# A change to a kernel

A Trainium2 kernel in Tile. Each change is traced through the code before it is run; then its result is given, and at the end why.

## The inputs

From the reference program:

~~~python
D_MODEL = 1024
BATCH = 1
SEQ = 256
DEPTH = 1
CHUNK = 64
D_MIX = 2 * D_MODEL
SSD_WIDTH = D_MIX // 2
SSD_HEAD_DIM = 64
SSD_HEADS = SSD_WIDTH // SSD_HEAD_DIM
SSD_GROUPS = 2
SSD_HPG = SSD_HEADS // SSD_GROUPS
SSD_STATE = 128
SSD_CONV = 4
SSD_CONV_CH = SSD_WIDTH + 2 * SSD_GROUPS * SSD_STATE
SC_WIDTH = D_MIX - SSD_WIDTH
SC_GROUP_DIM = 64
SC_GROUPS = SC_WIDTH // SC_GROUP_DIM
SC_CONV = 3
IN_COLS = SSD_WIDTH + SSD_CONV_CH + SSD_HEADS + 3 * SC_WIDTH
N_EXPERT_GROUPS = 4
EXPERTS_PER_GROUP = 8
N_EXPERTS = N_EXPERT_GROUPS * EXPERTS_PER_GROUP
TOP_K_IN_GROUP = 2
D_FF_EXPERT = D_MODEL // 2
EXPERT_BLOCK = 128
EPS = 1e-6
DEPTH_2 = 4
N_MIXERS = 3
N_FOX_LAYERS = (DEPTH_2 + 2) // 3
N_GLA_LAYERS = (DEPTH_2 + 1) // 3
N_GDN_LAYERS = DEPTH_2 // 3
RMS_EPS = 1e-6
FOX_HEADS = 8
FOX_HEAD_DIM = D_MODEL // FOX_HEADS
FOX_WIDTH = FOX_HEADS * FOX_HEAD_DIM
FOX_BLOCK = 128
FOX_FGATE_BIAS = 3.0
FOX_IN_DIM = 4 * FOX_WIDTH + FOX_HEADS
GLA_HEADS = 4
GLA_RANK = 16
def setup_inputs(seed=0):
    out = dict(first_inputs(seed))
    for name, value in second_inputs(seed + 1).items():
        if name != "x":
            out[name + "_2"] = value
    return out
def setup_inputs(seed=0):
    import zlib
    import numpy as np
    out = dict(_drawn_inputs(seed))
    spreads = {}
    factors = {'fox_q_gain_2': 8.0, 'fox_k_gain_2': 8.0, 'gla_o_gain_2': 4.555, 'gdn_o_gain_2': 5.685}
    for name, (base, spread) in spreads.items():
        noise = np.random.default_rng([zlib.crc32(name.encode()), seed]).standard_normal(out[name].shape)
        drawn = base * np.exp(spread * noise) if base else spread * noise
        out[name] = jnp.asarray(drawn.astype(out[name].dtype))
    for name, factor in factors.items():
        out[name] = (out[name] * factor).astype(out[name].dtype)
    return out
~~~

## The kernel

This version passes the check below. Parts that the changes do not touch are left out, as marked.

~~~python
from contextlib import ExitStack, nullcontext
import concourse.bass as bass
import concourse.tile as tile
from concourse import mybir
from concourse.bass import ds
from concourse._compat import with_exitstack
F32 = mybir.dt.float32
F32R = mybir.dt.float32r
BF16 = mybir.dt.bfloat16
I32 = mybir.dt.int32
AF = mybir.ActivationFunctionType
OP = mybir.AluOpType
AX = mybir.AxisListType
PSUM = bass.MemoryType.PSUM
P = 128
T = 256
D = 1024
KC = D // P
WIDE = T + 16
EPS = 1e-6
NEG = -1.0e30
class Env:
    def __init__(s, ctx, tc, ring=6):
        s.tc, s.nc, s.nring = tc, tc.nc, ring
        pool = lambda name, bufs, **kw: ctx.enter_context(tc.tile_pool(name=name, bufs=bufs, **kw))
# ... lines 26 to 37 stand in the diff
        nc = s.nc
        s.ident = s.const.tile([P, P], F32, name="ident")
        nc.gpsimd.memset(s.ident, 0.0)
        nc.gpsimd.affine_select(s.ident, s.ident, pattern=[[-1, P]], compare_op=OP.not_equal, fill=1.0,
                                base=0, channel_multiplier=1)
        s.ones = s.const.tile([P, P], F32, name="ones")
# ... lines 44 to 63 left out
    def load_rows(s, aps, name, **kw):
        nc = s.nc
        rows = s.tmp.tile([P, P], F32, name="rows", **(kw or dict(tag="junk", bufs=1)))
        at = 0
# ... lines 68 to 72 left out
        pt = s.ps.tile([P, 512], F32, name="ps")
# ... lines 74 to 91 left out
    def softplus(s, out, x, shape):
# ... lines 93 to 98 left out
        nc.scalar.activation(e, e, AF.Exp, scale=-1.0)
# ... lines 100 to 109 left out
    def bcast_rows(s, out, cols):
        nc = s.nc
        n = cols.shape[1]
        pt = s.ps.tile([P, 512], F32, name="ps")
        for j in range(n):
            nc.tensor.transpose(pt[:, j * P:(j + 1) * P], cols[:, j:j + 1].to_broadcast([P, P]), s.ident)
        nc.scalar.copy(out, pt[:, :n * P])
        return out
    def norm_begin(s):
        st = Env.__new__(Env)
        st.x = s.parts()
# ... lines 121 to 127 stand in the diff
        nc.vector.scalar_tensor_tensor(out[:, 1], x, g, out[:, 0], op0=OP.mult, op1=OP.subtract)
    def square_acc(s, acc, x, first):
        nc = s.nc
        if first:
            nc.scalar.activation(acc, x, AF.Square)
# ... lines 133 to 142 left out
        pt = s.ps.tile([P, 512], F32, name="ps")
# ... lines 144 to 149 left out
    def rstd_of(s, pt, width, n, name, pool=None):
# ... lines 151 to 157 left out
        pt = s.sums_tm(st.acc)
# ... lines 159 to 169 left out
        pt = s.pd.tile([P, 512], F32, name="pd")
# ... lines 171 to 175 left out
    def load_unit(s, W, r0, c0, n):
        out = []
        rows = D if n <= WIDE else D // 2
        for r in range(r0, r0 + D, rows):
            raw = s.ring.tile([P, KC * WIDE], F32, name="w")
            v = raw[:, :rows // P * n].rearrange("p (k c) -> p k c", k=rows // P)
            s.nc.sync.dma_start(v, W[r:r + rows, c0:c0 + n].rearrange("(k p) c -> p k c", p=P))
            out.append(v)
# ... lines 184 to 186 left out
    def split_unit(s, vs):
        nc = s.nc
        wh, wl = [], []
        for v in vs:
            n = v.shape[2]
            m = 4 if n <= WIDE else 2
            for k in range(0, v.shape[1], m):
                h = s.split.tile([P, 4 * WIDE], F32R, name="wh")[:, :m * n].rearrange("p (k c) -> p k c", k=m)
                l = s.split.tile([P, 4 * WIDE], F32R, name="wl")[:, :m * n].rearrange("p (k c) -> p k c", k=m)
                nc.scalar.copy(h, v[:, k:k + m])
                nc.vector.tensor_tensor(l, v[:, k:k + m], h, OP.subtract)
                wh += [h[:, i] for i in range(m)]
                wl += [l[:, i] for i in range(m)]
        return wh, wl
# ... lines 201 to 210 left out
    def dense(s, W, r0, c0, n, x, acc=None, start=True, stop=True, order=range(KC)):
        nc = s.nc
        wh, wl = s.take(W, r0, c0, n)
        if acc is None:
            acc = s.pd.tile([P, 2, T], F32, name="pd")
        for at, k in enumerate(order):
            for c in range(n // P):
                cs = slice(c * P, (c + 1) * P)
                for i, (w, p) in enumerate(((wh, 0), (wh, 1), (wl, 0))):
                    nc.tensor.matmul(acc[:, c], w[k][:, cs], x[:, k, p], start=start and c == 0 and at == 0 and i == 0,
                                     stop=stop and at == KC - 1 and i == 2, skip_group_check=True)
        s.ahead()
        return acc
    def dense_tm(s, W, c0, x, n=2 * T, order=range(KC), apart=False):
        nc = s.nc
        wh, wl = s.take(W, 0, c0, n)
# ... lines 227 to 234 left out
        for k, j in steps:
            ts = slice(j * P, (j + 1) * P)
            for i, (w, p) in enumerate(((wh, 0), (wh, 1), (wl, 0))):
# ... lines 238 to 241 left out
    def silu2(s, out, x, shape, name="th"):
        t = s.tmp.tile(shape, F32, name=name)
        s.nc.scalar.activation(t, x, AF.Tanh, scale=0.5)
        s.nc.vector.scalar_tensor_tensor(out, t, 1.0, x, op0=OP.add, op1=OP.mult)
        return out
    def cum_rows(s, ac, n, name):
        nc = s.nc
        cc = s.tmp.tile([P, 2, 64], F32, name="cc", tag="junk", bufs=1)
# ... lines 250 to 252 left out
        pt = s.ps.tile([P, 512], F32, name="ps")
# ... lines 254 to 256 left out
        hi = s.tmp.tile([64, T], F32R, tag="E", name="cum_hi")
# ... lines 258 to 262 left out
    def decay(s, h, rows, bias, out=None):
        nc = s.nc
        pe = s.ps.tile([P, 512], F32, name="ps")
        nc.tensor.matmul(pe[:, :384], s.pickr[:, h:h + 1].to_broadcast([64, P]), rows, start=True, stop=False,
# ... lines 267 to 269 left out
        E = None if out else s.tmp.tile([P, 384], F32, name="E")
# ... lines 271 to 274 left out
    def conv_silu(s, out, pq, rb2, w, b=None, after=None):
        nc = s.nc
        xp = s.pad
        with s.tc.issue_after(after) if after else nullcontext():
            nc.vector.tensor_tensor(xp[:, :, 4:], pq, rb2, OP.mult)
        cv = s.tmp.tile([P, 2, T], F32, name="cv")
        for i in range(2):
            if b is None:
                nc.scalar.activation(cv[:, i], xp[:, i, 4:], AF.Copy, scale=w(i, 3))
            else:
                nc.scalar.activation(cv[:, i], xp[:, i, 4:], AF.Identity, scale=w(i, 3), bias=b(i))
            for j in range(3):
                nc.vector.scalar_tensor_tensor(cv[:, i], xp[:, i, 1 + j:1 + j + T], w(i, j), cv[:, i],
                                               op0=OP.mult, op1=OP.add)
        t = s.tmp.tile([P, 2, T], F32, name="th")
        nc.scalar.activation(t, cv, AF.Tanh)
        out = cv if out is None else out
        nc.vector.scalar_tensor_tensor(out, t, 1.0, cv, op0=OP.add, op1=OP.mult)
        return out
def mixer(s, I, st, hT, cols, bc, later):
    nc = s.nc
    W = I["w_in"][0]
    rb = st.rb
    rb2 = rb[:, None, :].to_broadcast([P, 2, T])
    H, CB = 16, 384
    pdt = s.dense(W, 0, 2560, P, st.x)
    dtc = s.tmp.tile([16, T], F32, tag="E", name="dtc")
    nc.vector.tensor_tensor(dtc, pdt[:16, 0], rb[:16], OP.mult)
    pt = s.ps.tile([P, 512], F32, name="ps")
# ... lines 304 to 306 left out
    nc.vector.tensor_tensor(dtx, pt[:, :32].rearrange("p (j h) -> p j h", j=2),
                            bc["dt_bias"][:, None, :].to_broadcast([P, 2, H]), OP.add)
# ... lines 309 to 313 left out
    nc.vector.scalar_tensor_tensor(adt, dt, -1.0, an[:, None, :].to_broadcast([P, 2, H]), op0=OP.mult, op1=OP.mult)
    pt = s.ps.tile([P, 512], F32, name="ps")
# ... lines 316 to 324 left out
    xbc = s.act.tile([P, 12, T], F32, name="xbc")
    def xbc_pair(u):
        pq = s.dense(W, 0, 1024 + 256 * u, T, st.x)
        s.conv_silu(xbc[:, 2 * u:2 * u + 2], pq, rb2,
# ... lines 329 to 331 left out
    cbt = s.act.tile([P, 2, CB], F32, tag="b4a", name="cbt")
    for g in range(2):
        B, C = xbc[:, 8 + g], xbc[:, 10 + g]
        pt = s.ps.tile([P, 512], F32, name="ps")
# ... lines 336 to 341 left out
    for u in range(4):
        xbc_pair(u)
        pt = s.ps.tile([P, 512], F32, name="ps")
        for j in range(2):
            for i in range(2):
                nc.tensor.transpose(pt[:, (2 * j + i) * P:(2 * j + i + 1) * P], xbc[:, 2 * u + i, j * P:(j + 1) * P], s.ident)
        nc.vector.tensor_tensor(
            xdt[:, :, u * 256:(u + 1) * 256].rearrange("p j (h e) -> p j h e", h=4),
            pt.rearrange("p (j h e) -> p j h e", j=2, h=4),
            dt[:, :, 4 * u:4 * u + 4][:, :, :, None].to_broadcast([P, 2, 4, 64]), OP.mult)
        for c in (2 * u, 2 * u + 1):
            py = s.ps.tile([P, 512], F32, name="ps")
            for o in range(2):
                h = 2 * c + o
                E = s.decay(h, rows, lambda i: eb[:, 16 * i + h:16 * i + h + 1])
                M = s.tmp.tile([P, CB], F32, name="M")
                nc.vector.tensor_tensor(M, E, cbt[:, h // 8], OP.mult)
                half = slice(64 * o, 64 * o + 64)
                hs = slice(64 * h, 64 * h + 64)
                nc.tensor.matmul(py[half, :P], xdt[:, 0, hs], M[:, :P], start=True, stop=True)
                nc.tensor.matmul(py[half, P:T], xdt[:, 1, hs], M[:, P:T], start=True, stop=False)
                nc.tensor.matmul(py[half, P:T], xdt[:, 0, hs], M[:, T:], start=False, stop=True)
            nc.vector.scalar_tensor_tensor(y[:, c], xbc[:, c], bc["d_skip"][:, c:c + 1], py[:, :T], op0=OP.mult, op1=OP.add)
# ... lines 365 to 368 left out
    for u in range(4):
        pc = s.dense(W, 0, 3600 + 256 * u, T, st.x)
        cs_ = s.tmp.tile([P, 2, T], F32, name="cv")
        nc.vector.tensor_tensor(cs_, pc, rbsq[:, None, :].to_broadcast([P, 2, T]), OP.mult)
        pv = s.dense(W, 0, 4624 + 256 * u, T, st.x)
        xp = s.pad
        nc.vector.tensor_tensor(xp[:, :, 4:], pv, cs_, OP.mult)
        cv = s.tmp.tile([P, 2, T], F32, name="cv")
        for i in range(2):
            c = 2 * u + i
            nc.scalar.activation(cv[:, i], xp[:, i, 4:], AF.Copy, scale=sw[:, 16 + c:17 + c])
            for j in range(2):
                nc.vector.scalar_tensor_tensor(cv[:, i], xp[:, i, 2 + j:2 + j + T], sw[:, 8 * j + c:8 * j + c + 1],
                                               cv[:, i], op0=OP.mult, op1=OP.add)
        nc.vector.tensor_tensor(cv, cv, rb2, OP.mult)
        pb = s.dense(W, 0, 2576 + 256 * u, T, st.x)
        sc = s.tmp.tile([P, 2, T], F32, name="th")
        nc.vector.tensor_tensor(sc, pb, cv, OP.mult)
        sq = s.tmp.tile([P, 2, T], F32, name="sq")
        nc.scalar.activation(sq, sc, AF.Square)
        pt = s.ps.tile([P, 512], F32, name="ps")
# ... lines 390 to 397 left out
        nc.vector.tensor_copy(rx, r[:, :, None].to_broadcast([P, 8, 64]))
        pt = s.ps.tile([P, 512], F32, name="ps")
# ... lines 400 to 409 left out
    for g in range(2):
        acc = s.tmp.tile([P, 2, T], F32, tag="q", name="sqacc")
        for u in (2 * g, 2 * g + 1):
            pz = s.dense(W, 0, 256 * u, T, st.x)
            z = s.tmp.tile([P, 2, T], F32, name="cv")
            nc.vector.tensor_tensor(z, pz, rb2, OP.mult)
            s.silu2(z, z, [P, 2, T])
            nc.vector.scalar_tensor_tensor(y[:, 2 * u:2 * u + 2], z, 0.5, y[:, 2 * u:2 * u + 2], op0=OP.mult, op1=OP.mult)
            s.square_acc(acc, y[:, 2 * u:2 * u + 2], u == 2 * g)
        pt = s.sums_tm(acc)
# ... lines 420 to 431 left out
def load_x(s, I):
    nc = s.nc
    xt = s.act.tile([P, 2, D], F32, name="xdt")
    src = I["x"][0].rearrange("(j p) c -> p j c", p=P)
    for c in range(2):
        cs = slice(512 * c, 512 * c + 512)
        nc.sync.dma_start(xt[:, :, cs], src[:, :, cs])
    return xt
def norm_x(s, st, xt, mix, hT):
    nc = s.nc
    pts = []
    for u in range(4):
        pt = s.ps.tile([P, 512], F32, name="ps")
        for i in range(2):
            for j in range(2):
                nc.tensor.transpose(pt[:, (2 * i + j) * P:(2 * i + j + 1) * P],
                                    xt[:, j, (2 * u + i) * P:(2 * u + i + 1) * P], s.ident)
        pts.append(pt.rearrange("p (i t) -> p i t", i=2))
    ss = s.tmp.tile([P, 4], F32, name="ss")
    junk = s.tmp.tile([P, 512], F32, name="sq")
    def squares(c):
        for j in range(2):
            nc.scalar.activation(junk, xt[:, j, 512 * c:512 * c + 512], AF.Square, accum_out=ss[:, 2 * c + j:2 * c + j + 1])
# ... lines 455 to 495 left out
NE, NG, EPG, CAP, F = 32, 4, 8, 32, 512
def moe_consts(s, I, norm):
    nc = s.nc
    s.wr = s.const.tile([P, KC, NG + NE], F32, name="wr")
    nc.gpsimd.dma_start(s.wr[:, :, :NG], I["w_router_group"][0].rearrange("(k p) g -> p k g", p=P))
    for g in range(NG):
        nc.gpsimd.dma_start(s.wr[:, :, NG + EPG * g:NG + EPG * (g + 1)],
                            I["w_router_expert"][0, g].rearrange("(k p) e -> p k e", p=P))
    nc.gpsimd.tensor_tensor(s.wr, s.wr, norm[:, :, None].to_broadcast([P, KC, NG + NE]), OP.mult)
    s.norm8 = s.const.tile([P, KC], F32, name="norm8")
    nc.gpsimd.dma_start(s.norm8, I["norm_ffn"][0].rearrange("(p k) -> p k", k=KC))
    s.earlier = {}
    for n in (NG, EPG):
# ... lines 509 to 511 left out
    s.before = s.const.tile([P, P], BF16, name="before")
    nc.gpsimd.memset(s.before, 1.0)
    nc.gpsimd.affine_select(s.before, s.before, pattern=[[1, P]], compare_op=OP.is_gt, fill=0.0,
                            base=0, channel_multiplier=-1)
    s.onesb = s.const.tile([P, P], BF16, name="onesb")
    nc.gpsimd.memset(s.onesb, 1.0)
    s.slot = s.const.tile([P, CAP], F32, name="slot")
    nc.gpsimd.iota(s.slot, pattern=[[1, CAP]], base=-1000, channel_multiplier=0, allow_small_or_imprecise_dtypes=True)
def rank_of(s, v, name):
    nc = s.nc
    _, m, n = v.shape
    gt = s.tmp.tile([P, m, n, n], BF16, name=name + "_gt", tag="kk", bufs=1)
    eq = s.tmp.tile([P, m, n, n], BF16, name=name + "_eq", tag="qkp", bufs=1)
    vi = v[:, :, :, None].to_broadcast([P, m, n, n])
    vj = v[:, :, None, :].to_broadcast([P, m, n, n])
    nc.vector.tensor_tensor(eq, vj, vi, OP.is_equal)
    nc.vector.tensor_tensor(eq, eq, s.earlier[n][:, None].to_broadcast([P, m, n, n]), OP.mult)
    nc.vector.tensor_tensor(gt, vj, vi, OP.is_gt)
    nc.vector.tensor_tensor(gt, gt, eq, OP.add)
    r = s.tmp.tile([P, m, n], F32, name=name + "_rank", bufs=1)
    nc.vector.tensor_reduce(r, gt, AX.X, OP.add)
    return r
def route_begin(s):
    st = Env.__new__(Env)
    st.acc = s.tmp.tile([P, 2, T], F32, tag="q", name="sqacc")
    st.hn = s.act.tile([P, 2, KC, P], F32, tag="xdt", name="hn")
    st.logits = s.ps.tile([P, 512], F32, name="ps")
    return st
def route_pair(s, st, u, h):
    nc = s.nc
    n = NG + NE
    pt = s.ps.tile([P, 512], F32, name="ps")
# ... lines 544 to 551 left out
    for j in range(2):
        nc.scalar.copy(st.hn[:, j, :, 32 * u:32 * u + 32], pt[:, j * T:(j + 1) * T].rearrange("p (q k) -> p k q", k=KC))
# ... lines 554 to 558 left out
        pt = s.sums_tm(st.acc, sq)
        s.keep_warm(s.sums.ins, 16)
        st.r = s.rstd_of(pt[:, :2], D, 2, "rstd_moe", s.act)
def route(s, st):
    nc = s.nc
    el = s.tmp.tile([P, 2, NG, EPG], F32, name="logits", bufs=1)
    gl = s.tmp.tile([P, 2, NG], F32, name="glogits", bufs=1)
    L = st.logits[:, :2 * (NG + NE)].rearrange("p (j n) -> p j n", j=2)
    nc.vector.tensor_copy(gl, L[:, :, :NG])
    nc.vector.tensor_copy(el.rearrange("p j g e -> p j (g e)"), L[:, :, NG:])
    small = lambda n, name: s.tmp.tile([P, 2, n], F32, name=name, bufs=1)
# ... lines 570 to 585 stand in the diff
    nc.tensor.matmul(pt[:, :NE], s.before, cb[:, 0], start=True, stop=True)
    nc.tensor.matmul(pt[:, NE:2 * NE], s.before, cb[:, 1], start=True, stop=False)
    done = nc.tensor.matmul(pt[:, NE:2 * NE], s.onesb, cb[:, 0], start=False, stop=True)
    s.keep_warm(done.ins, 12)
    chosen = first_two("chosen", F32)
    pos = s.act.tile([P, 2, NE], F32, name="pos")
    nc.vector.scalar_tensor_tensor(pos, chosen, -1000.0, pt[:, :2 * NE].rearrange("p (j e) -> p j e", j=2),
# ... lines 593 to 599 stand in the diff
    nc.vector.tensor_tensor(ge, gl, gm.to_broadcast([P, 2, NG]), OP.subtract)
    for j in range(2):
        nc.scalar.activation(ge[:, j], ge[:, j], AF.Exp, scale=r[:, j:j + 1])
    gw = small(1, "gw")
    nc.vector.tensor_reduce(gw, ge, AX.X, OP.add)
    nc.vector.reciprocal(gw, gw)
    one, val = [], []
    for i in range(2):
        o = small(EPG, f"one{i}")
        nc.vector.tensor_scalar(o, rk, float(i), None, op0=OP.is_equal)
        m = small(EPG, "esm")
        nc.vector.tensor_tensor(m, es, o, OP.mult)
        v = small(1, f"val{i}")
        nc.vector.tensor_reduce(v, m, AX.X, OP.add)
        one.append(o)
        val.append(v)
    w1 = small(1, "w1")
    nc.vector.tensor_tensor(w1, val[1], val[0], OP.subtract)
    for j in range(2):
        nc.scalar.activation(w1[:, j], w1[:, j], AF.Exp, scale=r[:, j:j + 1])
    w0 = small(1, "w0")
# ... lines 621 to 624 left out
    g2 = small(EPG, "g2")
    nc.vector.tensor_tensor(g2, one[0], w0.to_broadcast([P, 2, EPG]), OP.mult)
    g3 = small(EPG, "g3")
    nc.vector.tensor_tensor(g3, one[1], w1.to_broadcast([P, 2, EPG]), OP.mult)
    nc.vector.tensor_tensor(g2, g2, g3, OP.add)
    gates = s.act.tile([P, 2, NE], F32, name="gates")
    nc.vector.tensor_tensor(gates.rearrange("p j (g e) -> p j g e", g=NG), gb,
                            g2[:, :, None, :].to_broadcast([P, 2, NG, EPG]), OP.mult)
    yield gates
    over = s.act.tile([P, 2, NE], F32, name="over")
    nc.vector.tensor_scalar(over, pos, float(CAP - 1000), None, op0=OP.is_ge)
    nc.vector.tensor_tensor(over, over, chosen, OP.mult)
    ob = s.tmp.tile([P, 2, NE], BF16, name="over_b", bufs=1)
    nc.vector.tensor_copy(ob, over)
    pt = s.ps.tile([P, 512], F32, name="ps")
# ... lines 640 to 643 left out
    tot = s.tmp.tile([P, 1], F32, name="over_sum", bufs=1)
    nc.vector.tensor_reduce(tot, pt[:, :NE], AX.X, OP.add)
    nc.vector.tensor_copy(cnt[:, NE:], tot)
    nc.vector.tensor_tensor(over, over, gates, OP.mult)
    yield over, cnt
class Stream:
    def __init__(s, env, half, other):
        s.e, s.n = env, 0
        def slot(pool, *tags):
# ... lines 653 to 674 stand in the diff
        out = []
        for h, t in enumerate(tiles):
            t = t.rearrange("p (a b) -> p a b", a=a)
            for k in range(0, a, step):
                s.e.nc.sync.dma_start(t[:, k:k + step], src[:, h * a + k:h * a + k + step])
            out += [t[:, k] for k in range(a)]
        return out
def overflow(s, I, hn, r, g, hT, over, cnt):
# ... lines 683 to 688 left out
    with s.tc.If(total > 0):
        with s.tc.For_i(0, NE, 1) as e:
            here = nc.values_load(cnt[0:1, ds(e, 1)], min_val=0, max_val=T)
            with s.tc.If(here > 0):
                pick = s.tmp.tile([P, NE], F32, name="ov_pick", bufs=1)
                nc.vector.tensor_scalar(pick, e0, now, None, op0=OP.is_equal)
                gate = s.tmp.tile([P, 2], F32, name="ov_gate", bufs=1)
                for j in range(2):
                    m = s.tmp.tile([P, NE], F32, name="ov_m", bufs=1)
                    nc.vector.tensor_tensor(m, pick, over[:, j], OP.mult)
                    nc.vector.tensor_reduce(gate[:, j:j + 1], m, AX.X, OP.add)
# ... lines 700 to 705 left out
                for c in range(KC):
                    pt = s.ps.tile([P, 512], F32, name="ps")
                    for j in range(2):
                        nc.tensor.transpose(pt[:, j * P:(j + 1) * P], hn[:, j, c], s.ident)
                    x = s.tmp.tile([P, T], F32, tag="E", name="ov_x")
                    nc.scalar.activation(x, pt[:, :T], AF.Copy, scale=g[:, c:c + 1])
                    for i, (tag, name) in enumerate((("cv", "w_gate"), ("th", "w_up"))):
                        w = load(tag, name, c, slice(0, 512))
                        for j in range(2):
                            nc.tensor.matmul(pts[2 * i + j], x[:, j * P:(j + 1) * P], w, start=c == 0, stop=c == KC - 1)
                ats = []
                for j in range(2):
                    x = s.tmp.tile([P, F], F32, tag="q", name="ov_g")
                    nc.vector.tensor_scalar(x, pts[j], r[:, j:j + 1], None, op0=OP.mult)
                    t = s.tmp.tile([P, F], F32, tag="sq", name="ov_t")
                    nc.scalar.activation(t, x, AF.Tanh, scale=0.5)
# ... lines 722 to 724 left out
                    pt = s.ps.tile([P, 512], F32, name="ps")
# ... lines 726 to 729 left out
                    ats.append(at)
                pts = [s.ps.tile([P, 512], F32, name="ps") for _ in range(4)]
                for f in range(4):
                    for h, tag in enumerate(("cv", "th")):
# ... lines 734 to 737 left out
                                                 w[:, c * P:(c + 1) * P], ats[j][:, f], start=f == 0 and c % 2 == 0 and j == 0,
                                                 stop=f == 3, skip_group_check=True)
                for u in range(4):
                    nc.vector.tensor_tensor(hT[:, 2 * u:2 * u + 2], hT[:, 2 * u:2 * u + 2],
                                            pts[u].rearrange("p (i t) -> p i t", i=2), OP.add)
# ... lines 743 to 749 stand in the diff
        a = 4 if name != "w_down" else 2
        return stream.load(I[name][0, e].rearrange("(p n) c -> p n c", p=P)[:, a * i:a * (i + 1)],
                           name == "w_down" and 4 * i + e >= 4 + NE - 1)
    order = [(name, e, i) for q in range(NE // 4) for name in ("w_gate", "w_up", "w_down") for i in range(2)
             for e in range(4 * q, 4 * q + 4)]
    order.insert(len(stream.first) - 1, order.pop(7))
    w = {}
    def ahead(q):
        for key in order[len(w):24 * (q + 1) + len(stream.cycle) - 1]:
            w[key] = load(*key)
    steps = route(s, rt)
    pos, r = next(steps), rt.r
    gates = None
    hn = rt.hn
    for q in range(NE // 4):
        s1 = s.tmp.tile([P, 2, 4, CAP], F32, name="E")
# ... lines 766 to 774 stand in the diff
            for c in range(4):
                for j in range(2):
                    nc.tensor.matmul(pt[:, c * P:(c + 1) * P], hn[:, j, 4 * h + c], sl[:, j], start=j == 0, stop=j == 1)
            for c in range(4):
                nc.scalar.activation(xt[:, 4 * h + c], pt[:, c * P:(c + 1) * P], AF.Copy, scale=g[:, 4 * h + c:4 * h + c + 1])
        gather(0)
        if q:
            gather(1)
        gates = next(steps) if q == 0 else gates
        gs = s.tmp.tile([P, 2, P], F32, name="rstd_b")
        nc.vector.tensor_tensor(gs.rearrange("p j (e c) -> p j e c", e=4), s1,
                                gates[:, :, 4 * q:4 * q + 4][:, :, :, None].to_broadcast([P, 2, 4, CAP]), OP.mult)
        pt = s.ps.tile([P, 512], F32, name="ps")
        for j in range(2):
            nc.tensor.transpose(pt[:, j * P:(j + 1) * P], gs[:, j], s.ident)
        gst = s.tmp.tile([P, T], F32, tag=("kk", "qkp")[q % 2], name="gst", bufs=1)
        nc.vector.tensor_copy(gst, pt[:, :T])
        ahead(q)
        if q == 2:
            overflow(s, I, hn, r, g, hT, *next(steps))
        def four(name):
            out = s.pd.tile([P, 512], F32, name="pd")
            for k in range(KC):
                for j in range(4):
                    mm = nc.tensor.matmul(out[32 * j:32 * j + 32], xt[:, k, 32 * j:32 * j + 32], w[name, 4 * q + j, k // 4][k % 4],
                                          start=k == 0, stop=k == KC - 1, tile_position=(0, 32 * j), skip_group_check=True)
                if q == 0 and k == 3 and name == "w_gate":
                    with s.tc.issue_after(mm.ins):
# ... lines 803 to 811 stand in the diff
        at = s.tmp.tile([P, 4, P], F32, name="sq")
        nc.scalar.copy(at, pt.rearrange("p (f t) -> p f t", f=4))
        ys = [s.tmp.tile([P, 512], F32, tag=tag, name="ys") for tag in "qk"]
        py = [s.pd.tile([P, 512], F32, name="pd") for _ in range(2)]
        for f in range(4):
            for h in range(2):
# ... lines 818 to 826 left out
            pt = s.ps.tile([P, 512], F32, name="ps")
# ... lines 828 to 834 left out
def second_cols(s, I):
# ... lines 836 to 845 left out
    qk = s.const.tile([P, 2], F32, name="fox_qk")
    nc.vector.scalar_tensor_tensor(qk, A[:, 104:106], float(P) ** -0.5, A[:, 106:108], op0=OP.mult, op1=OP.mult)
    cols["fox_qk"] = qk
# ... lines 849 to 875 left out
    s.above = s.const.tile([P, P // 2], F32, name="above")
    nc.gpsimd.memset(s.above, 0.0)
    nc.gpsimd.affine_select(s.above, s.above, pattern=[[-2, P // 2]], compare_op=OP.not_equal, fill=1.0, base=0,
                            channel_multiplier=1)
# ... lines 880 to 883 left out
def gate_z(s, st, zs, c0, pz):
# ... lines 885 to 887 left out
    t = s.tmp.tile([P, 512], F32, name="th") if n == T else None
    for j in range(2):
        tj = t[:, j * T:(j + 1) * T] if n == T else s.tmp.tile([P, 512], F32, name="th")
        nc.scalar.activation(tj, pz[j][:, :n], AF.Tanh, scale=st.rh[:, j:j + 1])
# ... lines 892 to 894 left out
    pt = s.ps.tile([P, 512], F32, name="ps")
# ... lines 896 to 898 left out
    pt = pt.rearrange("p (i t) -> p i t", i=2)
# ... lines 900 to 906 left out
def project(s, Wo, o, hT, order=range(KC)):
# ... lines 908 to 912 left out
def fox(s, I, idx, st, hT, cols, then=None, result=None):
    nc = s.nc
    W = I["fox_w_in_2"][idx]
# ... lines 916 to 918 left out
    zs = s.ring.tile([P, 2, D], F32, tag="w", name="zs")
# ... lines 920 to 928 left out
    def forget():
        pt = s.ps.tile([P, 512], F32, name="ps")
# ... lines 931 to 933 left out
        cc = s.tmp.tile([P, 2, P], F32, name="M")
# ... lines 935 to 939 left out
        pt = s.ps.tile([P, 512], F32, name="ps")
# ... lines 941 to 943 left out
        cr = s.tmp.tile([P, T], F32R, tag="kk", name="cr", bufs=1)
        nc.scalar.copy(cr, ct)
        cl = s.tmp.tile([P, T], F32R, tag="qkp", name="cl", bufs=1)
# ... lines 947 to 953 left out
        one = lambda n: s.ones[:n, None, :].to_broadcast([n, 2, P])
        pin = s.tc.keep_in_program_order
        pin(nc.scalar.copy(keys[64:].rearrange("p (j t) -> p j t", j=2), s.ones[64:, None, :].to_broadcast([64, 2, P])))
        pin(nc.scalar.copy(base[:64].rearrange("p (j t) -> p j t", j=2), one(64)))
        return keys, base
    def values(u):
        pv = tm(2048 + 512 * u)
        for j in range(2):
            nc.scalar.activation(v[:, j, 512 * u:512 * u + 512], pv[j], AF.Copy, scale=r[:, j:j + 1])
    n4, qk, E, PT, f = {}, {}, {}, {}, {}
    def normed(u, w):
        ss = s.tmp.tile([P, 2, 4], F32, name="ss")
        junk = s.tmp.tile([P, P], F32, name="junk", bufs=1)
        pq = tm(1024 * w + 512 * u)
        for j in range(2):
            for i in range(4):
                nc.scalar.activation(junk, pq[j][:, i * P:(i + 1) * P], AF.Square, scale=r[:, j:j + 1],
                                     accum_out=ss[:, j, i:i + 1])
        g = s.rstd_of(ss.rearrange("p j i -> p (j i)"), P, 8, "fq").rearrange("p (j i) -> p j i", j=2)
        nc.vector.tensor_tensor(g, g, r[:, :, None].to_broadcast([P, 2, 4]), OP.mult)
        yield
        for j in range(2):
            n = n4[w, j] = s.tmp.tile([P, 4, P], F32, name="cv")
            nc.vector.tensor_tensor(n, pq[j].rearrange("p (i d) -> p i d", i=4), g[:, j, :, None].to_broadcast([P, 4, P]), OP.mult)
    def turn(u, w):
        for o in range(2):
            pt = s.ps.tile([P, 512], F32, name="ps")
# ... lines 981 to 983 left out
            q = qk[2 * u + o, w] = s.tmp.tile([P, 2, T], F32, name="qk"[w])
            pt = pt.rearrange("p (i t) -> p i t", i=2)
            if w == 0:
                nc.scalar.activation(q, pt, AF.Copy, scale=cols["fox_qk"][:, idx:idx + 1])
# ... lines 988 to 990 left out
    def logits(u):
        for i in range(2):
            h = 2 * u + i
            q, k = qk[u, 0][:, i], qk[u, 1][:, i]
            lc = s.tmp.tile([P, T], F32R, tag=("kk", "qkp")[i], name="lc", bufs=1)
            nc.gpsimd.tensor_scalar(lc, base, s.pick[:, h:h + 1], None, op0=OP.mult)
            pl = s.ps.tile([P, 512], F32, name="ps")
# ... lines 998 to 1004 left out
            e = E[h] = s.tmp.tile([P, 384], F32, name="E")
            sm = s.tmp.tile([P, 2], F32, name="sm")
            for j, cs in enumerate(halves):
                nc.vector.tensor_reduce(m[:, j:j + 1], pl[:, cs], AX.X, OP.max, negate=True)
# ... lines 1009 to 1012 left out
    def flip(u):
        for h in (2 * u, 2 * u + 1):
            pt = s.ps.tile([P, 512], F32, name="ps")
            for a in range(3):
                nc.tensor.transpose(pt[:, a * P:(a + 1) * P], E[h][:, a * P:(a + 1) * P], s.ident)
            PT[h] = s.tmp.tile([P, 384], F32, name="M")
            nc.scalar.copy(PT[h], pt[:, :384])
    def attend(u):
        for h in (2 * u, 2 * u + 1):
            hs = slice(h * P, (h + 1) * P)
            po = s.ps.tile([P, 512], F32, name="ps")
# ... lines 1024 to 1026 left out
            for j in range(2):
                nc.scalar.activation(og[:, j, hs], po[:, j * P:(j + 1) * P], AF.Copy, scale=f[h][:, j:j + 1])
# ... lines 1029 to 1077 left out
def gla(s, I, st, hT, cols):
    nc = s.nc
    W = I["gla_w_in_2"][0]
# ... lines 1081 to 1084 left out
    zs = s.ring.tile([P, 2, D], F32, tag="w", name="zs")
    S = s.act.tile([P, 3, 4, 256], F32, tag="xbc", name="S")
    at = s.act.tile([P, 4, 2, P], F32, tag="b4b", name="at")
    kdt = s.act.tile([P, 2, 512], F32, tag="b4a", name="kdt")
# ... lines 1089 to 1094 left out
    first = s.dense_tm(W, 1024, st.x)
    gt = s.tmp.tile([P, 2, 32], F32, name="gt", bufs=1)
# ... lines 1097 to 1100 left out
    def values(u):
        pv = s.dense_tm(W, 1024 + 512 * u, st.x) if u else first
        for j in range(2):
            nc.scalar.activation(v[:, j, 512 * u:512 * u + 512], pv[j], AF.Copy, scale=r[:, j:j + 1])
    values(0)
    pt = s.ps.tile([P, 512], F32, name="ps")
    for j in range(2):
# ... lines 1108 to 1114 stand in the diff
        pt = s.ps.tile([P, 512], F32, name="ps")
        nc.tensor.matmul(pt, gl[:, j * P:(j + 1) * P], wg, start=True, stop=True)
        e = s.tmp.tile([P, 512], F32, tag="cv", name="e")
        nc.scalar.activation(e, pt, AF.Abs)
        nc.scalar.activation(e, e, AF.Exp, scale=-1.0)
        pts.append(pt)
        es.append(e)
    for j in range(2):
        nc.scalar.activation(es[j], es[j], AF.Ln, bias=1.0)
        nc.vector.scalar_tensor_tensor(la[:, j], pts[j], 0.0, es[j], op0=OP.min, op1=OP.subtract)
    values(1)
    qd, ki, kd = four[:, 0], four[:, 1], four[:, 3]
# ... lines 1127 to 1129 left out
    rb2 = rb[:, None, :].to_broadcast([P, 2, T])
    for u in range(2):
        pt = s.ps.tile([P, 512], F32, name="ps")
# ... lines 1133 to 1142 left out
        d = s.tmp.tile([P, 2, T], F32, name="th")
        nc.vector.tensor_tensor(d.rearrange("p i (n l) -> p i n l", n=4), bcc[:, :, :, 63:].to_broadcast([P, 2, 4, 64]), bcc,
# ... lines 1145 to 1147 left out
        nc.scalar.activation(ki[:, us], bc, AF.Exp, scale=-1.0)
        nc.vector.tensor_copy(dec[:, us], qd[:, us].rearrange("p i (n l) -> p i n l", n=4)[:, :, :, 63])
        nc.vector.tensor_tensor(qd[:, us], qd[:, us], rbq[:, None, :].to_broadcast([P, 2, T]), OP.mult)
# ... lines 1151 to 1159 left out
    def intra(u):
        us = slice(2 * u, 2 * u + 2)
        pt = s.ps.tile([P, 512], F32, name="ps")
# ... lines 1163 to 1166 left out
        pt = s.ps.tile([P, 512], F32, name="ps")
# ... lines 1168 to 1171 left out
        nc.vector.copy_predicated(at[:, us].rearrange("p i j t -> p (i j) t"),
                                  s.btri.bitcast(I32)[:, None, :].to_broadcast([P, 4, P]),
# ... lines 1174 to 1178 left out
            pt = s.ps.tile([P, 512], F32, name="ps")
# ... lines 1180 to 1185 left out
    def result(u):
        ss = s.tmp.tile([P, 2, 2], F32, name="ss")
        junk = s.tmp.tile([P, T], F32, tag="M", name="junk")
        pos = []
        for i in range(2):
            h = 2 * u + i
            po = s.ps.tile([P, 512], F32, name="ps")
# ... lines 1193 to 1202 left out
            pos.append(po)
        f = s.rstd_of(ss.rearrange("p i j -> p (i j)"), 256, 4, "fq").rearrange("p (i j) -> p i j", i=2)
        nc.vector.tensor_tensor(f, f, st.rh[:, None, :].to_broadcast([P, 2, 2]), OP.mult)
        for i in range(2):
            hv = slice(512 * u + 256 * i, 512 * u + 256 * i + 256)
            for j in range(2):
                nc.scalar.activation(og[:, j, hv], pos[i][:, j * T:(j + 1) * T], AF.Copy, scale=f[:, i, j:j + 1])
# ... lines 1210 to 1227 left out
def gdn(s, I, st, hT, cols):
    nc = s.nc
    W = I["gdn_w_in_2"][0]
    rb2 = st.rb[:, None, :].to_broadcast([P, 2, T])
    cw = cols["gconv_w"]
    r = st.r
    zs = s.ring.tile([P, 2, D], F32, tag="w", name="zs")
    pz = s.dense_tm(W, 2816, st.x, WIDE)
    first = s.dense(W, 0, 512, T, st.x)
# ... lines 1237 to 1246 left out
    nc.vector.scalar_tensor_tensor(g, sp[:, :, :8], -1.0, an[:, None, :].to_broadcast([P, 2, 8]), op0=OP.mult, op1=OP.mult)
    pt = s.ps.tile([P, 512], F32, name="ps")
# ... lines 1249 to 1257 left out
    def unit(u):
        pq = first if u == 2 else s.dense(W, 0, 256 * u, T, st.x)
        return s.conv_silu(None, pq, rb2, lambda i, j: cw[:, 16 * j + 2 * u + i:16 * j + 2 * u + i + 1], after=made.get(2))
    def l2(k, q):
        pt = s.ps.tile([P, 512], F32, name="ps")
# ... lines 1263 to 1275 left out
        for w, x in enumerate((k, q)):
            pt = s.ps.tile([P, 512], F32, name="ps")
            for a in range(4):
                nc.tensor.transpose(pt[:, a * P:(a + 1) * P], f[:, 4 * w + a:4 * w + a + 1].to_broadcast([P, P]), s.ident)
            n = s.tmp.tile([P, 2, T], F32, name="kq"[w])
            nc.vector.tensor_tensor(n, pt.rearrange("p (i t) -> p i t", i=2), x, OP.mult)
            out.append(n)
        return out
# ... lines 1284 to 1290 stand in the diff
                       else s.tmp.tile([P, 384], F32, tag="M", name="qkp"))
    qkp = {}
    def queries(g4):
        for h in (2 * g4, 2 * g4 + 1):
            nc.vector.tensor_tensor(Qd[:, h], Qd[:, h], qkp[g4][:, :T], OP.mult)
            nc.vector.tensor_tensor(Qx[:, h], Qx[:, h], qkp[g4][:, T:], OP.mult)
    def systems(u, kn, qn):
        for i in range(2):
# ... lines 1299 to 1301 left out
            for x in (k, q):
                pt = s.ps.tile([P, 512], F32, name="ps")
# ... lines 1304 to 1306 left out
                prod.append(s.tmp.tile([P, 384], F32, name="kk", bufs=1) if x is k else keep(g4))
# ... lines 1308 to 1328 left out
        pt = s.ps.tile([P, 512], F32, name="ps")
# ... lines 1330 to 1332 left out
    def first(g4):
        t, v = sys4(Tm, g4), sys4(Vm, g4)
        nc.gpsimd.tensor_copy(v, s.ident[:, None, :].to_broadcast([P, 4, P]))
        odd = lambda x: x.rearrange("p o (n c) -> p o n c", c=2)[:, :, :, 1]
        made[g4] = nc.vector.copy_predicated(odd(v.rearrange("p (o j) t -> p o (j t)", o=2)).rearrange("p o (j n) -> p o j n", j=2),
                                  s.above.bitcast(I32)[:, None, None, :].to_broadcast([P, 2, 2, P // 2]),
                                  odd(U[:, 2 * g4:2 * g4 + 2, :T]).rearrange("p o (j n) -> p o j n", j=2)).ins
        nc.scalar.copy(t, flip(v))
    for g4 in range(4):
        first(g4)
    X, last = {}, [None]
# ... lines 1344 to 1346 left out
    def lower(i):
        lev, g4 = divmod(i, 4)
        t = sys4(Tm, g4)
        pt = s.ps.tile([P, 512], F32, name="ps")
# ... lines 1351 to 1353 left out
        X[i] = s.tmp.tile([P, 4, P], F32, tag="kq"[i % 2], name="X")
        xl, xr = halves(X[i], lev)
        nc.gpsimd.memset(xr, 0.0)
        nb = P // (4 << lev)
        last[0] = nc.vector.tensor_tensor(
            xl, halves(pt.rearrange("p (a t) -> p a t", a=4), lev)[0],
                                s.below[:, lev, :nb][:, None, :, None].to_broadcast([P, 4, nb, 2 << lev]), OP.mult).ins
    def update(i):
        lev, g4 = divmod(i, 4)
        t, v, x = sys4(Tm, g4), sys4(Vm, g4), X[i]
        l, m, out, side = (v, x, t, 0) if lev < 4 else (x, v, v, 1)
        out = halves(out, lev)[side]
        pt = s.ps.tile([P, 512], F32, name="ps")
# ... lines 1367 to 1378 left out
        pt = s.ps.tile([P, 512], F32, name="ps")
# ... lines 1380 to 1401 left out
        pt = s.ps.tile([P, 512], F32, name="ps")
# ... lines 1403 to 1414 left out
    def across(g4, j):
        pb = s.ps.tile([P, 512], F32, name="ps")
# ... lines 1417 to 1420 left out
        nb = nbs[g4] = s.tmp.tile([P, T], F32, tag="E", name="nb") if g4 % 2 else s.tmp.tile([P, T], F32, tag="M", name="nb")
# ... lines 1422 to 1430 left out
    def result(u):
        ss = s.tmp.tile([P, 8], F32, name="ss")
        junk = s.tmp.tile([P, P], F32, name="junk", bufs=1)
        po, pts = [], []
        for g4 in (2 * u, 2 * u + 1):
            pt = s.ps.tile([P, 512], F32, name="ps")
            pts.append(pt)
# ... lines 1438 to 1445 left out
        for a, x in enumerate(po):
            if a < 4:
                nc.scalar.activation(junk, x, AF.Square, accum_out=ss[:, a:a + 1])
            elif a % 4 == 0:
                sq = s.tmp.tile([P, 512], F32, name="sq")
                nc.scalar.activation(sq, pts[a // 4], AF.Square)
                nc.vector.tensor_reduce(ss[:, a:a + 4], sq.rearrange("p (a d) -> p a d", a=4), AX.X, OP.add)
# ... lines 1453 to 1457 left out
        nc.vector.tensor_tensor(f2, f2, st.rh[:, None, :].to_broadcast([P, 4, 2]), OP.mult)
# ... lines 1459 to 1480 left out
def between(s, cols):
    nc = s.nc
    gg = s.const.tile([P, KC], F32, name="gg")
    nc.vector.tensor_tensor(gg, cols["final"], cols["norm"][:, :KC], OP.mult)
    st = s.norm_begin()
    st.acc2 = s.tmp.tile([P, 2, T], F32, tag="q", name="sqacc2")
    def pair(u, h):
# ... lines 1488 to 1492 left out
        for i in range(2):
            nc.scalar.activation(sq[:, i], h[:, i], AF.Square, scale=cols["final"][:, 2 * u + i:2 * u + i + 1])
        if u:
            nc.vector.tensor_tensor(st.acc2, st.acc2, sq, OP.add)
    def end(hT):
# ... lines 1498 to 1502 left out
        rr = s.tmp.tile([P, 4], F32, name="rstd1", bufs=1)
# ... lines 1504 to 1506 left out
        def finish():
            rb1 = s.tmp.tile([P, T], F32, name="rstd_b")
            s.bcast_rows(rb1, rr[:, :2])
            for c in range(KC):
                nc.vector.scalar_tensor_tensor(hT[:, c], hT[:, c], cols["final"][:, c:c + 1], rb1, op0=OP.mult, op1=OP.mult)
        return st, finish
    return pair, end
# ... lines 1514 to 1523 left out
def token_rows(s, hT):
    nc = s.nc
    rows = s.act.tile([P, 2, D], F32, tag="xbc", name="rows")
    for u in range(4):
        pt = s.ps.tile([P, 512], F32, name="ps")
# ... lines 1529 to 1533 left out
def store(s, Wo, x, rows, out, order):
    nc = s.nc
    for u in range(2):
        acc = s.dense_tm(Wo, 512 * u, x, order=order, apart=u == 1)
        for j in range(2):
            o = s.tmp.tile([P, 512], F32, name="cv")
# ... lines 1540 to 1545 left out
def two_blocks(ctx: ExitStack, tc: tile.TileContext, I, out):
    s = Env(ctx, tc)
    nc = s.nc
    hT = s.const.tile([P, KC, T], F32, name="hT")
    pairs = lambda t, u: t[:, 2 * u:2 * u + 2]
    xt = load_x(s, I)
# ... lines 1552 to 1554 left out
    norm = norm_x(s, st, xt, mix, hT)
# ... lines 1556 to 1573 left out
    pair = end = None
    for u in moe(s, I, rt, s.norm8, hT):
        if u == 0:
            pair, end = between(s, cols2)
        pair(u, pairs(hT, u))
# ... lines 1579 to 1582 left out
    for n, layer in enumerate(layers):
        nxt = None
        for u in layer():
            if u == 0:
                nxt = s.norm_begin()
            s.norm_pair(nxt, u, pairs(hT, u), cols2["norm"][:, KC * (n + 1) + 2 * u:KC * (n + 1) + 2 * u + 2])
# ... lines 1589 to 1610 left out
~~~

## The check

Each version is built for the chip and then run in the instruction-level simulator with its race detector on. The run must end, and the outputs must be finite and agree with the reference within bounds. A version can fail by a data race, a semaphore race, a deadlock, NaN or inf, wrong values, a read of memory that it has not written, or a refusal by the build. The simulator fills memory that was never written with NaN and refuses most reads of bytes that still belong to an earlier tile. Tile gives a tile its slot at its first write; tiles of one tag take their slots in the order in which the code first writes them, while other ready work may be reordered; a deadlock over slots is found when the kernel is built.

## Change 1, to the kernel above

~~~diff
--- before.py
+++ after.py
@@ -26,12 +26,13 @@
         s.const = pool("const", 1)
         s.ring = pool("ring", ring)
         s.split = pool("split", 3)
-        s.xp = pool("xp", 2)
+        s.xp = pool("xp", 1)
         s.act = pool("act", 1)
         s.tmp = pool("tmp", 2)
         s.pd = pool("pd", 4, space=PSUM)
         s.ps = pool("ps", 4, space=PSUM)
         s.quiet = s.nc.vector
+        s.xtag = "x1"
         s.plan, s.ready, s.loaded = [], None, {}
         s.make_consts()
     def make_consts(s):
@@ -121,7 +122,10 @@
         st.acc = s.tmp.tile([P, 2, T], F32, tag="q", name="sqacc")
         return st
     def parts(s):
-        return s.xp.tile([P, KC, 2, T], F32R, name="x")
+        return s.xp.tile([P, KC, 2, T], F32R, tag=s.turn_x(), name="x")
+    def turn_x(s):
+        s.xtag = "x0" if s.xtag == "x1" else "x1"
+        return s.xtag
     def split_act(s, out, x, g):
         nc = s.nc
         nc.scalar.activation(out[:, 0], x, AF.Copy, scale=g)
@@ -570,16 +574,17 @@
     gone = small(NG, "gone")
     nc.vector.tensor_scalar(gone, rank_of(s, gl, "rg"), 0.0, None, op0=OP.is_equal)
     gb = gone[:, :, :, None].to_broadcast([P, 2, NG, EPG])
-    every = rank_of(s, el.rearrange("p j g e -> p (j g) e"), "re").rearrange("p (j g) e -> p j g e", j=2)
-    def inside(name, v):
-        em = s.tmp.tile([P, 2, NG, EPG], F32, name="em", bufs=1)
-        nc.vector.tensor_tensor(em, v, gb, OP.mult)
-        o = small(EPG, name)
-        nc.vector.tensor_reduce(o, em.rearrange("p j g e -> p j e g"), AX.X, OP.add)
-        return o
+    em = s.tmp.tile([P, 2, NG, EPG], F32, name="em", bufs=1)
+    nc.vector.tensor_tensor(em, el, gb, OP.mult)
+    es = small(EPG, "es")
+    nc.vector.tensor_reduce(es, em.rearrange("p j g e -> p j e g"), AX.X, OP.add)
+    rk = rank_of(s, es, "re")
+    two = small(EPG, "two")
+    nc.vector.tensor_scalar(two, rk, 1.5, None, op0=OP.is_lt)
     def first_two(name, dt):
         o = s.act.tile([P, 2, NE], dt, name=name)
-        nc.vector.scalar_tensor_tensor(o.rearrange("p j (g e) -> p j g e", g=NG), every, 1.5, gb, op0=OP.is_lt, op1=OP.mult)
+        nc.vector.tensor_tensor(o.rearrange("p j (g e) -> p j g e", g=NG),
+                                two[:, :, None, :].to_broadcast([P, 2, NG, EPG]), gb, OP.mult)
         return o
     cb = first_two("chosen_b", BF16)
     pt = s.ps.tile([P, 512], F32, name="ps")
@@ -593,7 +598,6 @@
                                    op0=OP.mult, op1=OP.add)
     yield pos
     r = st.r
-    es, rk = inside("es", el), inside("rk", every)
     gm = small(1, "gm")
     nc.vector.tensor_reduce(gm, gl, AX.X, OP.max)
     ge = small(NG, "ge")
@@ -653,22 +657,23 @@
             return lambda: [pool.tile([P, KC * T // len(tags)], F32, tag=tag, name="we") for tag in tags]
         def more():
             return [env.tmp.tile([P, 512], F32, tag=tag, name="we") for tag in ("k", "k", "q")] + [env.act.tile([P, 512], F32, name="we4")]
-        s.cycle = [slot(env.ring, "w")] * env.nring + [slot(env.split, "wh", "wl")] * 3
-        s.cycle += [slot(env.act, "b4a", "b4b"), slot(env.act, "xbc")]
-        s.first = [more, s.cycle[-2], s.cycle[-1], slot(env.act, "y"), slot(env.tmp, "cv", "th", "cv", "th")]
         pair = []
         def second(i):
             def tiles():
                 if i == 0:
-                    pair.append(env.xp.tile([P, 2, KC * T], F32, tag="x", name="we"))
-                return [pair[0][:, i]]
+                    pair.append(env.xp.tile([P, 2, KC * T], F32, tag=env.xtag, name="we"))
+                return [pair[-1][:, i]]
             return tiles
-        s.first += [lambda: [other]] + s.cycle[:-2] + [second(0), second(1)]
+        env.turn_x()
+        early = [slot(env.act, "b4a", "b4b"), slot(env.act, "xbc"), slot(env.act, "y")]
+        late = [slot(env.ring, "w")] * env.nring + [slot(env.split, "wh", "wl")] * 3 + [second(0), second(1)]
+        s.cycle = early + late
+        s.first = [more] + early + [slot(env.tmp, "cv", "th", "cv", "th"), lambda: [other]] + late
         s.first.append(lambda: [env.tmp.tile([P, 512], F32, tag="sq", name="we") for _ in range(2)]
                        + [half[:, 512 * i:512 * i + 512] for i in range(2)])
     def load(s, src, fine):
         i = s.n - len(s.first)
-        tiles = s.first[s.n]() if i < 0 else s.cycle[(i - 2) % len(s.cycle)]()
+        tiles = s.first[s.n]() if i < 0 else s.cycle[i % len(s.cycle)]()
         s.n += 1
         a = src.shape[1] // len(tiles)
         step = 1 if fine else a
@@ -743,7 +748,7 @@
             nc.vector.tensor_scalar(now, now, 1.0, None, op0=OP.add)
 def moe(s, I, rt, g, hT):
     nc = s.nc
-    xt4 = s.xp.tile([P, 4, KC, P], F32, tag="x", name="xt")
+    xt4 = s.xp.tile([P, 4, KC, P], F32, tag=s.turn_x(), name="xt")
     xt2 = xt4[:, :2]
     stream = Stream(s, xt4[:, 1].rearrange("p k t -> p (k t)"), xt4[:, 2:].rearrange("p i k t -> p (i k t)"))
     def load(name, e, i):
@@ -766,9 +771,7 @@
         for j in range(2):
             nc.vector.tensor_tensor(s1[:, j], pos[:, j, 4 * q:4 * q + 4][:, :, None].to_broadcast([P, 4, CAP]),
                                     s.slot[:, None, :].to_broadcast([P, 4, CAP]), OP.is_equal)
-        sl = s.tmp.tile([P, 2, 4 * CAP], F32, name="M")
-        for j in range(2):
-            nc.vector.tensor_scalar(sl[:, j], s1[:, j].rearrange("p e c -> p (e c)"), r[:, j:j + 1], None, op0=OP.mult)
+        sl = s1.rearrange("p j e c -> p j (e c)")
         xt = xt2[:, q % 2]
         def gather(h):
             pt = s.ps.tile([P, 512], F32, name="ps")
@@ -803,9 +806,18 @@
                         gather(1)
             return out
         pg = four("w_gate")
-        a = s.silu2(s.tmp.tile([P, F], F32, name="cv"), pg, [P, F])
+        pt = s.ps.tile([P, 512], F32, name="ps")
+        for j in range(2):
+            nc.tensor.matmul(pt[:, :1], sl[:, j], r[:, j:j + 1], start=j == 0, stop=j == 1)
+        rs = s.tmp.tile([P, 2], F32, name="rslot")
+        nc.vector.tensor_scalar(rs[:, :1], pt[:, :1], 0.5, None, op0=OP.mult)
+        nc.vector.scalar_tensor_tensor(rs[:, 1:], rs[:, :1], 2.0, rs[:, :1], op0=OP.mult, op1=OP.mult)
+        t = s.tmp.tile([P, F], F32, name="th")
+        nc.scalar.activation(t, pg, AF.Tanh, scale=rs[:, :1])
+        a = s.tmp.tile([P, F], F32, name="cv")
+        nc.vector.scalar_tensor_tensor(a, t, 1.0, pg, op0=OP.add, op1=OP.mult)
         pu = four("w_up")
-        nc.vector.scalar_tensor_tensor(a, a, 0.5, pu, op0=OP.mult, op1=OP.mult)
+        nc.vector.scalar_tensor_tensor(a, a, rs[:, 1:], pu, op0=OP.mult, op1=OP.mult)
         pt = s.ps.tile([P, 512], F32, name="ps")
         for f in range(4):
             nc.tensor.transpose(pt[:, f * P:(f + 1) * P], a[:, f::4], s.ident)
@@ -1108,7 +1120,7 @@
         nc.tensor.transpose(pt[:32, j * P:(j + 1) * P], gt[:, j], s.ident)
     gl = s.tmp.tile([32, T], F32, tag="E", name="gl")
     nc.vector.tensor_copy(gl, pt[:32, :T])
-    four = s.xp.tile([P, 4, 4, T], F32, tag="x", name="qk")
+    four = s.xp.tile([P, 4, 4, T], F32, tag=s.turn_x(), name="qk")
     la = four[:, 2].rearrange("p a b -> p (a b)").rearrange("p (j c) -> p j c", j=2)
     pts, es = [], []
     for j in range(2):
@@ -1284,7 +1296,7 @@
     U = s.act.tile([P, 8, 384], F32, tag="xbc", name="U")
     Qd = s.act.tile([P, 8, T], F32, tag="y", name="Qd")
     Qx = s.act.tile([P, 8, P], F32, tag="b4b", name="Qx")
-    TV = s.xp.tile([P, 2, 16, P], F32, tag="x", name="TV")
+    TV = s.xp.tile([P, 2, 16, P], F32, tag=s.turn_x(), name="TV")
     Tm, Vm = TV[:, 0], TV[:, 1]
     two = s.act.tile([P, 2, 384], F32, tag="b4a", name="qkp")
     keep = lambda g4: (two[:, g4] if g4 < 2 else s.tmp.tile([P, 384], F32, name="qkp", bufs=1) if g4 == 2
~~~

### Trace

1. Hunks in order.
- `xp` goes from 2 bufs to 1, and `s.xtag = "x1"` is added.
- `parts` takes `turn_x()`, so tiles alternate between tags x0 and x1.
- `route` ranks the experts inside the chosen group (`es`, `rk`, `two`) in place of ranking all groups.
- `Stream` gets a 14-entry cycle that includes `y` and both halves of an xp tile. The index becomes `i % len`.
- `moe` turns the tag for `xt4`, and `sl` becomes a view of `s1` (tag E).
- The rstd factor moves behind the gate product, through a one-column matmul and `rslot`.
- `four` in gla and `TV` in gdn take `turn_x()`.

2. Size of xp. `[P, KC, 2, T]` fp32 is 8·2·256·4 = 16384 bytes. `xt4` is 4·8·128·4 = 16384, `four` is 4·4·256·4 = 16384, and `TV` is 2·16·128·4 = 16384. Two tags of one buffer equal the old two buffers of one tag.

3. Tag rotation. Each tile now needs the tile before it on its own tag released, where formerly either slot would do. Does any tile outlive its successor? The first call gives x0 for the mixer's `st.x`. In gla, `st.x` is followed by `four`; in gdn, by `TV`. The output operands of these layers are created in omitted lines, but the printed reads of `st.x` are the projections at the front. `nxt = s.norm_begin()` comes when the layer yields, after its inner tiles are spent. Whether an omitted line still names tag "x" cannot be seen.

4. Tags around `moe`. `xt4` turns the tag once and `Stream.__init__` turns it again, so `xt4` and the pair lie on opposite tags. `second` reads `env.xtag` only when a load is made. Could `between` turn it first? `between` runs at the first yield of `moe`, and its `norm_begin` turns back to the tag of `xt4`. The `moe` yields stand in an omitted tail; `pair(u, pairs(hT, u))` adds up the squares of finished `hT` columns, so they belong to q = 7, after `ahead(7)`. By then every load has been made. `st.x` on the tag of `xt4` waits for the q = 7 gate and up products, which precede it in code.

5. Stream counts. `first` has 1+3+1+1+11+1 = 18 entries; the old list had 5+1+9+2+1 = 18, with the same slots in the same order. `order.insert(17, order.pop(7))` keeps its meaning. `cycle` has 3+6+3+2 = 14 entries. Load 18 takes b4a/b4b (held by load 1), 19 takes xbc (2), 20 takes y (3), 21 to 26 take the ring (6 to 11), 27 to 29 the split tiles (12 to 14), and 30 and 31 the pair (15, 16). Dropping the `- 2` fits, since the cycle now begins with the early slots.

6. Deadlock over the stream. `ahead(0)` makes loads 0 to 36, `ahead(2)` 61 to 84, `ahead(5)` up to 156. From load 32 on, load i waits for the reads of i − 14. Load 36 waits for 22, a q = 0 down block. Load 84 waits for 70, read after `overflow` at q = 2. In the earlier code the last load there was 81, which with an 11-entry cycle also waited for 70, so the reach past the conditional is unchanged.
A pair tile is released only when both halves are read. Load 156 has (156−18) mod 14 = 12, so it is `second(0)` and waits for 142 and 143. Load 143 is the last down block of q = 5, and its readers need no load after 143. Load 157 is made in `ahead(6)` and writes `pair[-1][:, 1]`, the tile that 156 opened. The last pair is 184 and 185, both below 192, so no half stays unwritten. No cycle arises.

7. The moved first load (17) goes to `sq`, `sq` and `half`, which is `xt4[:, 1]`. `xt2[:, 1]` is written by the q = 1 gather, after `four("w_gate")` of q = 0 has read that weight. The tracked write-after-read holds.

8. Routing. `es` sums `el * gb` over groups with exactly one `gone` equal to 1, so it is exact. `rank_of(s, es, "re")` has m = 2, n = 8, for which `s.earlier[8]` exists. `two` is `[P, 2, 8]` and is broadcast as `two[:, :, None, :]`, the shape already used for `g2`. `two`, `es` and `rk` each have one buffer, with no second allocation under those names before their last reads. `first_two` is called twice and both calls read the live `two`. The removed `inside` calls supplied `es` and `rk` after the yield; both now exist earlier, in the same generator.

9. `sl` is `s1` as `[P, 2, 128]`, with column e·32 + c. `four` writes partitions 32·j onwards for expert j, so `matmul(pt[:, :1], sl[:, j], r[:, j:j + 1])` puts the rstd of slot (e, c) on the matching partition. Contraction is over 128 tokens, both operands are fp32 in SBUF, and the output is one PSUM column. `start` on j = 0 clears the bits of its own bank only, as the Trainium skill's PSUM page describes. An empty slot gives 0, and its `pg` is 0 too.

10. Algebra. `rs[:, :1]` = r/2 and `rs[:, 1:]` = (r/2)·2·(r/2) = r²/2. The wanted value is r·pg·(1+tanh(r·pg/2))/2·r·pu = r²/2·(1+t)·pg·pu. The two `scalar_tensor_tensor` lines form it. Each takes one PSUM tensor (`pg`, then `pu`), so VectorE's limit of one PSUM tensor input is kept. The `[P, 1]` scale and scalar are fp32 from SBUF.

11. Slots of `t` and `a`. Load 4 holds both buffers of `cv` and `th`; it is a gate block, read inside `four("w_gate")`. `t` and `a` are first written after that. `rslot` costs a few bytes, and tag M is no longer taken here.

12. Lifetime of `s1`. It now lives past `overflow` at q = 2, where `ov_x` also uses tag E with two buffers. Can the eight `ov_x` tiles starve? `s1` of q = 2 holds one slot and the other becomes free once q = 1 is done. Each `ov_x` is read by its own matmuls before the next is written, so one slot is enough. The tag of `at` in `overflow` is omitted; at `[P, 4, P]` it would exceed the 384 columns that the printed E tiles show. The gathers and `gs` read `s1` before that point, and nothing writes it in place.

13. Overflow consistency. `overflow` applies `r[:, j:j + 1]` itself to products of raw `hn`, and still gets the same `r`. Gathering raw `hn` with exact ones loses nothing in fp32.

14. Weighing. No fault is certain on the printed lines. The riskiest new access is the rewritten pair tile, closed by `return [pair[-1][:, i]]` together with the fixed tag from `env.turn_x()`; next is `s1` living across the conditional, closed by the sequential use of `ov_x`. The version is expected to pass, with some doubt left over slots in omitted lines.

Verdict before the run: it passes the check (chance of passing: 84 in 100).

### Result

The version deadlocked.

~~~text
DeadlockException: Deadlock detected!
Tile we_3536 (needed by I-3537, InstDMACopy from kernel.py::684) is waiting for a slot of tag 'y' of pool 'act' (bufs=1); all of that tag's slots are held by we_3327.
Tile we_3550 (needed by I-3552, InstDMACopy from kernel.py::684) is waiting for a slot of tag 'wh' of pool 'split' (bufs=3); all of that tag's slots are held by we_3341, we_3345, we_3349.
Tile we_3538 (needed by I-3539, InstDMACopy from kernel.py::684) is waiting for a slot of tag 'w' of pool 'ring' (bufs=6); all of that tag's slots are held by we_3329, we_3331, we_3333, we_3335, we_3337, we_3339.
Tile we_3551 (needed by I-3553, InstDMACopy from kernel.py::684) is waiting for a slot of tag 'wl' of pool 'split' (bufs=3); all of that tag's slots are held by we_3342, we_3346, we_3350.
Tile we_3565 (needed by I-3567, InstDMACopy from kernel.py::684) is waiting for a slot of tag 'b4a' of pool 'act' (bufs=1); all of that tag's slots are held by we_3356.
Tile we_3562 (needed by I-3563, InstDMACopy from kernel.py::684) is waiting for a slot of tag 'x0' of pool 'xp' (bufs=1); all of that tag's slots are held by we_3353.
Tile we_3566 (needed by I-3568, InstDMACopy from kernel.py::684) is waiting for a slot of tag 'b4b' of pool 'act' (bufs=1); all of that tag's slots are held by we_3357.
Tile we_3569 (needed by I-3570, InstDMACopy from kernel.py::684) is waiting for a slot of tag 'xbc' of pool 'act' (bufs=1); all of that tag's slots are held by we_3534.
Tile ov_x_3669 (needed by I-3625, BassTileConditionalBlock from kernel.py::694) is waiting for a slot of tag 'E' of pool 'tmp' (bufs=2); only 1 of that tag's slots is held (by E_3498), but this control-flow block can't start until as many are free as its body uses.
If the tiles on a line above must be live at the same time, raise bufs= for their tag or give some of them another tag.
  line 1619, in kernel: with tile.TileContext(nc, schedule_with_timeline_sim=True) as tc:
~~~

## Trying a fix

The last tile line decides: `ov_x_3669` needs tag `E` of `tmp`, and the conditional starts only when both slots its body uses are free. One is held by `E_3498`, the `s1` of q = 2. The change made `sl` a view of `s1` and reads it in the one-column `rslot` matmul after `four("w_gate")`, which follows `overflow`. So the block waits for `s1`, and the release of `s1` waits for a read behind the block. Step 12 counted one slot as enough. The `y`, `w`, `wh`, `wl`, `b4a`, `b4b`, `x0` and `xbc` lines are weight loads queued behind q = 2 reads. A repair must put the last read of `s1` before the conditional. Computing `rs` there keeps the view and needs only `sl` and `r`, both ready.

~~~diff
--- before.py
+++ after.py
@@ -793,4 +793,10 @@
         gst = s.tmp.tile([P, T], F32, tag=("kk", "qkp")[q % 2], name="gst", bufs=1)
         nc.vector.tensor_copy(gst, pt[:, :T])
+        pt = s.ps.tile([P, 512], F32, name="ps")
+        for j in range(2):
+            nc.tensor.matmul(pt[:, :1], sl[:, j], r[:, j:j + 1], start=j == 0, stop=j == 1)
+        rs = s.tmp.tile([P, 2], F32, name="rslot")
+        nc.vector.tensor_scalar(rs[:, :1], pt[:, :1], 0.5, None, op0=OP.mult)
+        nc.vector.scalar_tensor_tensor(rs[:, 1:], rs[:, :1], 2.0, rs[:, :1], op0=OP.mult, op1=OP.mult)
         ahead(q)
         if q == 2:
@@ -807,10 +813,4 @@
             return out
         pg = four("w_gate")
-        pt = s.ps.tile([P, 512], F32, name="ps")
-        for j in range(2):
-            nc.tensor.matmul(pt[:, :1], sl[:, j], r[:, j:j + 1], start=j == 0, stop=j == 1)
-        rs = s.tmp.tile([P, 2], F32, name="rslot")
-        nc.vector.tensor_scalar(rs[:, :1], pt[:, :1], 0.5, None, op0=OP.mult)
-        nc.vector.scalar_tensor_tensor(rs[:, 1:], rs[:, :1], 2.0, rs[:, :1], op0=OP.mult, op1=OP.mult)
         t = s.tmp.tile([P, F], F32, name="th")
         nc.scalar.activation(t, pg, AF.Tanh, scale=rs[:, :1])
~~~

At q = 2 both gathers, `gs` and the `rslot` matmul now read `s1` before `overflow`, so both `E` slots can become free. Only `rs` crosses the block, under tag `rslot`, which no printed line of the body uses; its PSUM tile is released by the first `tensor_scalar`. Values and tile counts stay the same. A second slot fault in left-out lines of `overflow` or in the longer weight stream could still appear, which is the main doubt. Chance of passing: 86 in 100.

The patched version passed the check.

The run confirms that moving the `rslot` matmuls ahead of `overflow` ends the deadlock; the patched version was not run on a chip. The patch cures the fault, keeps the view and gives up only the freedom to compute `rs` later. "A repair must" is too strong: giving `s1` a tag that the body does not use, where SBUF has room, would also keep it from holding an `E` slot. "Only `rs` crosses the block" is false: `xt` does too, written by the gathers and read by `four`.

## Why change 1 failed

The rule that decides the case comes from the message: a conditional block starts only when as many slots of a tag are free as its body uses. The late matmul cannot slip ahead, since its `pt` is a `ps` tile, the body of the block takes `ps` tiles too, and tiles of one tag are first written in code order. Before the change `sl` was its own `M` tile, so the last read of `s1` was the `gs` product ahead of `overflow`.

On a chip. The build stops while the instructions are being ordered, so no program exists and nothing reaches a chip.

The trace in hindsight. Step 12 asked the right question, whether the `ov_x` tiles can starve, but treated the body as straight-line code that hands a slot on. It did not ask what a `tc.If` block needs free at its start, though such a block is scheduled as one unit.

It also wrote "The gathers and `gs` read `s1` before that point" as if those were all the readers. Step 9 had already quoted `matmul(pt[:, :1], sl[:, j], r[:, j:j + 1])`, which reads the same bytes. Listing the readers of `s1` against the place of `overflow`, then placing that `pt` in the order of tag `ps`, would have shown the loop.

Step 6's "No cycle arises" holds only if the block can start. Step 14 named "the sequential use of `ov_x`" as what closes the risk of `s1` living across the conditional; it closes nothing.

To carry over. When a change lets a tile live longer, as when a copy becomes a view of it, list every reader of that tile and compare each with any conditional block that uses the same tag. The block needs its slots free before it starts, so a reader placed after it can deadlock the build even where straight-line code would manage with one slot.
